# A change to a kernel

A Trainium2 kernel in raw Bass. Each change is traced through the code before it is run; then its result is given, and at the end why.

## The inputs

From the reference program:

~~~python
D_MODEL = 1024
BATCH = 1
SEQ = 512
DEPTH = 1
CHUNK = 64
EPS = 1e-6
A_HEADS = 8
A_HEAD_DIM = 64
A_WIDTH = A_HEADS * A_HEAD_DIM
A_LEFT_CHUNKS = 8
A_MAX_REL = 128
B_HEADS = 8
B_KEY_DIM = 64
B_VAL_DIM = 64
B_KWIDTH = B_HEADS * B_KEY_DIM
B_VWIDTH = B_HEADS * B_VAL_DIM
C_HEADS = 8
C_Q_RANK = 256
C_KV_RANK = 128
C_NOPE = 64
C_ROPE = 32
C_V = 64
C_WIDTH = C_HEADS * C_V
C_QBLOCK = 128
ROPE_BASE = 10000.0
N_BRANCH = 3
BRANCH_WIDTH = 512
D_FF = 4 * D_MODEL
IN_SPLIT_SIZES = (A_WIDTH, A_WIDTH, A_WIDTH,
                  B_KWIDTH, B_KWIDTH, B_VWIDTH, B_VWIDTH,
                  C_Q_RANK, C_KV_RANK, C_ROPE,
                  N_BRANCH * D_MODEL)
IN_COLS = sum(IN_SPLIT_SIZES)
DEPTH_2 = 2
HEAD_DIM = 64
N_FOX_HEADS = D_MODEL // (2 * HEAD_DIM)
N_RET_HEADS = D_MODEL // (2 * HEAD_DIM)
FOX_WIDTH = N_FOX_HEADS * HEAD_DIM
RET_WIDTH = N_RET_HEADS * HEAD_DIM
MIX_WIDTH = FOX_WIDTH + RET_WIDTH
D_FF_2 = -(-8 * D_MODEL // (3 * 128)) * 128
CONV_WIDTH = 3
def setup_inputs(seed=0):
    out = dict(first_inputs(seed))
    for name, value in second_inputs(seed + 1).items():
        if name != "x":
            out[name + "_2"] = value
    return out
def setup_inputs(seed=0):
    import zlib
    import numpy as np
    out = dict(_drawn_inputs(seed))
    spreads = {}
    factors = {'rel_bias': 8.766,
     'mla_q_norm_g': 7.885,
     'mla_kv_norm_g': 6.112,
     'forget_bias_2': 25.696,
     'conv_b_2': 8.0,
     'ple_norm_w_2': 5.489,
     'hgrn_norm_g': 6.527}
    for name, (base, spread) in spreads.items():
        noise = np.random.default_rng([zlib.crc32(name.encode()), seed]).standard_normal(out[name].shape)
        drawn = base * np.exp(spread * noise) if base else spread * noise
        out[name] = __import__('jax').numpy.asarray(drawn.astype(out[name].dtype))
    for name, factor in factors.items():
        out[name] = (out[name] * factor).astype(out[name].dtype)
    return out
~~~

## The kernel

This version passes the check below. Parts that the changes do not touch are left out, as marked.

~~~python
import numpy as np
import concourse.bass as bass
from concourse import mybir
F32 = mybir.dt.float32
F32R = mybir.dt.float32r
U32 = mybir.dt.uint32
I32 = mybir.dt.int32
ALU = mybir.AluOpType
ACT = mybir.ActivationFunctionType
AX = mybir.AxisListType
P = 128
T = 512
# ... lines 13 to 15 left out
HEADS = 8
PAIRS = HEADS // 2
HD = 64
# ... lines 19 to 27 left out
QR, KVR, NOPE, ROPE = 256, 128, 64, 32
QH = NOPE + ROPE
MASKED = -1.0e30
LEVELS = (0, 256, 128, 64, 32, 16, 8, 4, 2, 1)
LOOK = 2
N_A, N_B, N_MA, N_C, N_UP, N_MB, N_MC, N_O, N_FF = 0, 12, 28, 44, 48, 52, 68, 84, 92
# ... lines 34 to 44 left out
for _name, _n in [("one", 1), ("eps", 1), ("gn_eps", 1), ("inv_freq", 1), ("mix_g", KD), ("ffn_g", KD), ("q_g", 2), ("kv_g", 1),
                  ("hgrn_g", 1), ("lb", PAIRS), ("mid_g", KD), ("final_g", KD), ("mid_attn", KD), ("attn_w", LAYERS * KD), ("ffn_w", LAYERS * KD),
# ... lines 47 to 49 left out
def build(nc, dram, out):
# ... lines 51 to 54 left out
    def alias(name, base, shape, dt=F32, skip=0):
        return nc.alloc_sbuf_tensor_at(name, shape, dt, offset=offset[base] + skip)
# ... lines 57 to 63 left out
    y_lo = sb("y_lo", [P, 12, T], F32R)
    wa = sb("wa", [P, 8, T])
    wb = sb("wb", [P, 8, T])
    wv = sb("wv", [P, TT, T])
    qcur = sb("qcur", [P, 2, T])
    kcur = sb("kcur", [P, 2, T])
    vcur = sb("vcur", [P, TT, P])
    probs = sb("probs", [P, 2, T])
# ... lines 72 to 77 left out
    cols = sb("cols", [P, 20])
    rstd = sb("rstd", [P, T])
    c = {n: consts[:, i, :] for i, n in enumerate(CONSTS)}
    neg_max = [cols[:, 0:1], cols[:, 1:2]]
    prob_sum = [cols[:, 2:3], cols[:, 3:4]]
    inv_sum = [cols[:, 8:9], cols[:, 9:10]]
    lower, rest, ln_rest = cols[:, 4:8], cols[:, 10:14], cols[:, 16:20]
    merged_hi = alias("merged_hi", "wa", [P, KD, T], F32R)
    merged_lo = alias("merged_lo", "wb", [P, KD, T], F32R)
    positions = alias("positions", "vcur", [P, T], I32)
    tail = 8 * T * 4
    decay_tmp = alias("decay_tmp", "y_hi", [P, T], skip=tail)
    s_diag = alias("s_diag", "y_hi", [P, 2, TT, P], skip=tail)
# ... lines 91 to 97 stand in the diff
             [alias("s_ret2", "act_hi", [P, 1280]), alias("s_ret3", "act_hi", [P, 1280], skip=1280 * 4)]]
    decay_tile = [tab] + [alias(f"decay{p}", "act_lo", [P, 2, T], skip=(p - 1) * 2 * T * 4) for p in range(1, PAIRS)]
    v_ret = [vcur[:, :, :], kcur[:, 0, :].rearrange("p (t f) -> p t f", f=P)]
    s_off = (0, 512, 896, 1152)
    aug = slice(HD, HD + 2)
    padded = alias("padded", "tab", [P, T + 2])
    acc = nc.alloc_psum_tensor("acc", [P, 4, T], F32)
    sc = nc.alloc_psum_tensor("sc", [P, 2, T], F32)
    po = nc.alloc_psum_tensor("po", [P, T], F32)
    pt = nc.alloc_psum_tensor("pt", [P, T], F32)
    vstage = qcur[:, 1, :]
    rotated = wb[:, 1, :]
# ... lines 110 to 116 left out
    b_stat = [qcur[:, 0, :], qcur[:, 1, :], kcur[:, 0, :], kcur[:, 1, :]]
    lev_bank = [sc[:, 0, :], sc[:, 1, :], acc[:, 0, :], acc[:, 1, :]]
    cum_dram = nc.dram_tensor("cum_dram", (2, HEADS, T), F32).ap()
    def attn_tiles(l):
        return (y_hi, y_lo, 4) if l else (act_hi, act_lo, 0)
    def par(name, i=0, rows=P):
        first = PARAMS[name][0]
        if isinstance(i, int):
            return params[0:rows, first + i:first + i + 1]
        return params[0:rows, bass.ds(i + first, 1)]
    sems, starts = {}, {}
    def S(name, start=0):
        if name not in sems:
            sems[name] = nc.alloc_semaphore(name)
            if start:
                starts[name] = start
        assert starts.get(name, 0) == start, name
        return sems[name]
# ... lines 135 to 144 left out
    def settle(eng):
        eng.sem_inc(passed, 1)
# ... lines 147 to 149 left out
    n_levels = len(LEVELS)
    def level_bank(n, hh):
        return (po, pt)[hh][:, :] if n % 2 else sc[:, hh, :]
    def exponent_tile(n):
        return kcur[:, 1, :] if n % 2 else qcur[:, 1, :]
    def each_of_four(eng, body):
        with eng.Fori(0, 3) as i:
            body(i, False)
        body(3, True)
# ... lines 159 to 161 left out
    with block as blk:
        @blk.sync
        def _(sp):
            sp.wait_ge(started, 1)
            def load(src, layer, first, count):
# ... lines 167 to 171 left out
                if pairs:
                    with sp.Fori(0, pairs) as i:
# ... lines 174 to 200 left out
            sp.wait_ge(lo_done, N_PANELS + LOOK + 2)
        @blk.tensor
        def _(pe):
# ... lines 204 to 256 left out
            def softmax_pair(pair, scores_of, guest, shares, values=None, src=vstage, rope=None, ready=0):
# ... lines 258 to 281 left out
                at = 0
# ... lines 283 to 329 left out
            def scores_a(p):
                return lambda qt: head_scores(qt, False, True, wa[:, p, :], wa[:, p + 4, :])
            def scores_c(p):
                def scores(qt):
                    kw = (qt + 1) * P
                    cut = slice(qt * P, kw)
                    for hh in range(2):
                        rows = slice(HD * hh, HD * hh + HD)
                        nc.tensor.matmul(sc[:, hh, 0:kw], wa[rows, p, cut], wa[rows, p + 4, 0:kw],
                                         start=True, stop=False)
                    for hh in range(2):
                        at = HD * hh + ROPE * (p % 2)
                        rows = slice(at, at + ROPE)
                        nc.tensor.matmul(sc[:, hh, 0:kw], qcur[rows, p // 2, cut], kcur[rows, 0, 0:kw],
# ... lines 344 to 364 left out
            for p in range(PAIRS):
                pe.wait_ge(acc_free, N_A + 9 + p + 4)
                softmax_pair(p, scores_a(p), guest_panels(p * 4 + N_B, N_B), SHARES8, p, src=wv[:, p, :])
            pe.wait_ge(acc_free, N_MA + 4)
            pe.wait_ge(S("soft_y"), PAIRS)
            pe.wait_ge(S("b_qsilu"), PAIRS)
            def merge_group(first, base):
                def piece(i):
# ... lines 373 to 377 left out
                    if u == 2 and k == 0 and base == 4:
                        pe.wait_ge(S("b_y"), PAIRS)
# ... lines 380 to 393 left out
            with pe.Fori(0, PAIRS) as p:
                piece, at = merge_group(p * 4 + N_MA, 0), 0
                pe.wait_ge(S("b_values"), p + 1)
                transpose_values("b", p, pt, probs_t[:, 1, :])
                for v, half in enumerate(LEVELS):
                    if v:
                        pe.wait_ge(S("b_x", 1), p * 9 + (v + 1))
                        pe.wait_ge(S("b_x0"), p * 9 + v)
                    else:
                        pe.wait_ge(S("b_k"), p + 1)
                        pe.wait_ge(S("b_q"), p + 1)
                    pe.wait_ge(S("b_sfree", 1), p * n_levels + max(v, 1))
                    if v == 1:
                        pe.wait_ge(S("b_ofree", 1), p + 1)
                    n_cuts, w = (TT, P) if half == 0 else (2, 256) if half == 256 else (2, P) if half == P else (TT, HD)
                    step = P if half in (0, 256) else 2 * w
                    for t in range(n_cuts):
                        for hh in range(2):
                            rows = slice(HD * hh, HD * hh + HD)
                            if half == 0:
                                keys, queries = kcur[rows, 0, t * P:(t + 1) * P], tab[rows, 0, t * P:(t + 1) * P]
                            else:
                                q0 = 0 if half == 256 else t * w
                                keys, queries = tab[rows, v % 2, t * step:t * step + P], x_queries[rows, v % 2, q0:q0 + w]
                            last = nc.tensor.matmul(level_bank(v, hh)[:, t * w:(t + 1) * w], keys, queries,
                                                    start=True, stop=True)
                    last.then_inc(S("b_s", 1), 1)
                    for i in range(at, at + LEVEL_SHARES[v]):
                        piece(i)
                    at += LEVEL_SHARES[v]
                assert at == 24
                linear_outputs("b", p, hgrn_piece)
            pe.wait_ge(S("b_ofree", 1), PAIRS + 1)
            gemm(0, N_C, 2, KD, act_in)
            for p in range(PAIRS):
                head_mean("b_sq", p + 1, "b_mean", p, b_stat[p])
            def latent_sum(first, count):
                for k in range(first, first + count):
                    pe.wait_ge(S("c_sq"), k + 1)
                    last = nc.tensor.matmul(latent_bank[first // 2], c["ones"], wa[:, 4 + k, :],
# ... lines 434 to 436 left out
            gemm(0, N_C + 2, 1, KD, act_in)
            gemm(0, N_C + 3, 1, KD, act_in)
# ... lines 439 to 454 left out
            pe.wait_ge(S("b_rstd"), PAIRS)
# ... lines 456 to 460 left out
            for m, bank in enumerate((po, pt)):
                pe.wait_ge(S("c_qraw"), m + 1)
                nc.tensor.matmul(bank[:, :], c["rope"], qcur[:, m, :], start=True, stop=True).then_inc(S("c_rot"), 1)
# ... lines 464 to 466 left out
            for t in range(TT):
                cut = slice(t * P, (t + 1) * P)
                last = products(acc[:, t, :], (y_hi[:, 10, cut], y_lo[:, 10, cut]),
# ... lines 470 to 473 left out
            for p in range(PAIRS):
                pe.wait_ge(S("c_qr"), p // 2 + 1)
                softmax_pair(p + 4, scores_c(p), merge_group(p * 4 + N_MB, 4), SHARES6, ready=p * P)
            with pe.Fori(0, 4) as i:
                piece = merge_group(i * 4 + N_MC, 8)
                for j in range(24):
                    if j == 2 * KD:
                        pe.wait_ge(S("soft_y"), 2 * PAIRS)
# ... lines 482 to 485 left out
            with pe.Fori(0, 3) as i:
                gemm(i * 16, N_FF + 16, 8, KD, act_in)
                gemm(i * 16, N_FF + 24, 8, KD, y_in, (S("g_split"), i * 8 + 8))
            for l in range(LAYERS):
# ... lines 490 to 510 left out
                def scores_r(p):
# ... lines 512 to 515 left out
                    for u in range(8):
# ... lines 517 to 519 left out
                        nc.tensor.matmul(lev_bank[u % 4][:, 0:T - jt * P], wa[rows, p + 4, jt * P:(jt + 1) * P],
                                         wa[rows, p, jt * P:T], start=True, stop=True).then_inc(S("r_s"), 1)
                def outputs_r(p):
# ... lines 523 to 525 left out
                    for it in range(TT):
                        for jt in range(it + 1):
                            for hh in range(2):
                                rows = slice(HD * hh, HD * hh + HD)
                                at = s_off[jt] + (it - jt) * P
# ... lines 531 to 590 left out
        def _(act):
# ... lines 592 to 623 left out
            def ln_exp_table():
                nc.scalar.preload_act_table_set("natural_log_exp_and_others")
# ... lines 626 to 651 left out
            def softmax_pair(pair, guest, work=None, scale=1.0):
                unit0 = pair * 8
                def expo(u):
# ... lines 655 to 657 left out
                    nc.scalar.activation(probs[:, u % 2, 0:kw], sc[:, u % 2, 0:kw], ACT.Exp, bias=neg_max[u % 2],
# ... lines 659 to 673 left out
            def in_place(func, ready, done, k, tile, **kw):
                act.wait_ge(S(ready), k + 1)
                settle(act)
                nc.scalar.activation(tile, tile, func, **kw).then_inc(S(done), 1)
            ln_exp_table()
# ... lines 679 to 688 left out
            in_place(ACT.Exp, "b_lb", "b_lbexp", 0, lower)
            split_ahead(0, 0, N_A + 3, 6)
            for k in range(2):
                in_place(ACT.Sin, "c_angle", "c_sincos", k, sincos[:, k, :])
            ln_exp_table()
# ... lines 694 to 696 left out
            act.dma_start(tab[:, :, :], dram["bias"][0]).then_inc(S("a_bias"), 16)
            def pair_a(p, last):
                def gates_b(qt):
                    tmp = decay_tmp[:, :]
                    if qt == 3 and not last:
                        act.dma_start(tab[:, :, :], dram["bias"][p + 1]).then_inc(S("a_bias"), 16)
                    if qt == 1:
                        act.wait_ge(S("b_z"), p + 1)
                        settle(act)
                        nc.scalar.activation(tmp, tmp, ACT.Exp)
                        act.drain()
                        nc.scalar.activation(tmp, tmp, ACT.Ln, bias=par("one")).then_inc(S("b_softplus"), 1)
                    if qt == 2:
                        in_place(ACT.Exp, "b_neglog", "b_inv", p, tmp)
                    if qt == 3:
                        in_place(ACT.Ln, "b_mixed", "b_mixedlog", p, tmp)
                    if qt == 4:
                        in_place(ACT.Silu, "b_g", "b_gsilu", p, wb[:, p + 4, :])
                        nc.scalar.activation(wa[:, p, :], wa[:, p, :], ACT.Silu).then_inc(S("b_qsilu"), 1)
                        ln_exp_table()
                def weights(qt):
                    if qt < 4:
# ... lines 719 to 732 stand in the diff
                for n in range(1, n_levels):
                    h = LEVELS[n]
                    e0, e1 = halves(exponent_tile(n), h)
                    x0 = halves(tab[:, n % 2, :], h)[0]
                    act.wait_ge(S("b_d"), p * 9 + n)
                    act.wait_ge(S("b_s", 1), p * n_levels + max(n, 1))
                    nc.scalar.activation(x0, e0, ACT.Exp).then_inc(S("b_x0"), 1)
# ... lines 740 to 755 stand in the diff
            high(0, 0, N_C + LOOK)
            high(0, 0, N_C + LOOK + 1)
            for k in range(2):
                nc.scalar.copy(tab[:, k, :], sincos[:, k, :])
            act.drain().then_inc(S("c_sincos"), 1)
            def latent_square(k):
                act.wait_ge(S("c_raw"), k + 1)
                settle(act)
                nc.scalar.activation(wa[:, 4 + k, :], wv[:, k, :], ACT.Square).then_inc(S("c_sq"), 1)
            def latent_factor(k, scale):
                act.wait_ge(S("c_sum"), k + 1)
                dst = probs[:, k, :]
                nc.scalar.activation(dst, latent_bank[k], ACT.Ln, bias=par("eps"), scale=scale).then_inc(S("c_ln"), 1)
# ... lines 769 to 773 left out
            for p in range(PAIRS):
                act.wait_ge(S("b_mean"), p + 1)
                nc.scalar.activation(b_stat[p], mean_bank[p], ACT.Ln, bias=par("eps"))
            latent_factor(0, 1.0 / QR)
            for p in range(PAIRS):
# ... lines 779 to 789 left out
            evacuate_c(0, [(wa[:, h, :], acc[:, h, :], QH ** -0.5) for h in (2, 3)], "c_qn")
            high(0, 0, N_MB)
            act.wait_ge(S("b_y"), PAIRS)
            settle(act)
            evacuate_c(1, [(qcur[:, 0, :], po[:, :], 1.0)], "c_qraw")
            evacuate_c(1, [(qcur[:, 1, :], pt[:, :], 1.0)], "c_qraw")
            high(0, 0, N_MB + 1)
            evacuate_c(2, [(wa[:, 4 + h, :], acc[:, h, :], 1.0) for h in (2, 3)], "c_kn")
            act.wait_ge(S("c_kr"), 1)
            act.wait_ge(gemm_done, panel_done(N_UP + 3))
            settle(act)
# ... lines 801 to 803 left out
            with act.Fori(0, PAIRS) as p:
                def gates_and_weights(qt):
                    if qt != 3:
                        j = (0, 1, 2, 0, 3)[qt]
                        high(p * 2, p * 4, N_MB + LOOK + j, 512 if j < 2 else 1024)
                    if qt == 4:
                        for j in range(2):
                            in_place(ACT.Sigmoid, "m_z", "m_gate", p * 2 + (8 + j), tab[:, j, :])
                        ln_exp_table()
                softmax_pair(p + 4, gates_and_weights)
            def merge_c(i):
                for j in range(4):
                    high(i * 2, i * 4, N_MC + LOOK + j, 512 if j < 2 else 1024)
                    if j < 2:
                        in_place(ACT.Sigmoid, "m_z", "m_gate", i * 2 + (16 + j), probs[:, j, :])
# ... lines 819 to 822 left out
            with act.Fori(0, 4) as i:
                merge_c(i)
            ln_exp_table()
# ... lines 826 to 828 left out
            def hidden_chunk(i, last, skip=0):
                def four(ii, skip=0):
                    for j in range(4):
                        if j >= skip:
# ... lines 833 to 846 left out
            for l in range(LAYERS):
# ... lines 848 to 852 left out
                nc.scalar.activation(fl, fl, ACT.Ln, bias=par("one", rows=8)).then_inc(S("f_softplus"), 1)
                high(half, full, N_BLOCK1 + O_F + 2 + LOOK)
                act.wait_ge(S("f_cum"), l + 1)
                act.dma_start(cum_dram[0], wb[0:8, 6, :]).then_inc(S("cum_stored"), 16)
                act.dma_start(cum_dram[1], wb[0:8, 7, :]).then_inc(S("cum_stored"), 16)
# ... lines 858 to 860 left out
                def aug_rows(p):
                    act.dma_start(qcur[HD:HD + 1, :, :], cum_dram[0:1, bass.ds(p * 2, 2), :]).then_inc(S("f_aug"), 16)
                    act.dma_start(kcur[HD + 1:HD + 2, :, :], cum_dram[1:2, bass.ds(p * 2, 2), :]).then_inc(S("f_aug"), 16)
# ... lines 864 to 887 left out
                for p in range(PAIRS):
                    act.wait_ge(S("r_d"), l * 4 + (p + 1))
                    nc.scalar.activation(wb[:, p, :], wa[:, p, :], ACT.Square).then_inc(S("r_sq"), 1)
                for p in range(PAIRS):
                    act.wait_ge(S("r_var"), l * 4 + (p + 1))
                    factor(wb[:, p, :], ret_bank[p], 1.0, "gn_eps").then_inc(S("r_rstd"), 1)
# ... lines 894 to 926 left out
                for m in range(KD):
# ... lines 928 to 934 left out
                    nc.scalar.copy(wa[:, m, :], acc[:, (O_PLE + m) % 4, :]).then_inc(S("e_free"), 1)
# ... lines 936 to 956 left out
            for k in (0, 1, 6, 2, 3, 7, 4, 5):
                act.wait_ge(S("out_ready" if k < 6 else "out_ready_too"), k + 1 if k < 6 else k - 5)
                act.dma_start(out[k * P:(k + 1) * P, :], wb[:, k, :]).then_inc(S("out_stored"), 16)
            act.wait_ge(S("out_stored"), 16 * KD)
        @blk.vector
        def _(dve):
# ... lines 963 to 980 left out
            def add_to_x(layer, first, normed=None):
                def one(n, slot, i):
                    dve.wait_ge(gemm_done, panel_done(n))
                    v.tensor_tensor(x[:, i, :], x[:, i, :], acc[:, slot, :], ALU.add).then_inc(acc_free, 1)
# ... lines 985 to 992 left out
            def low_of_tile(name, k, src, hi, lo):
                dve.wait_ge(S(name + "_hi"), k + 1)
                v.tensor_tensor(lo, src, hi, ALU.subtract).then_inc(S(name + "_split"), 1)
# ... lines 996 to 999 left out
            def norm_tile(r, k, odd, gains, i0=0, dst=(act_hi, act_lo, 0)):
                if gains:
                    dve.wait_ge(S("norm_hi"), r * 8 + k + 1)
                    hi, lo = (half[:, dst[2] + k, :] for half in dst[0:2])
                    v.scalar_tensor_tensor(lo, x[:, k, :], par(gains, i0 + k), hi,
                                           ALU.mult, ALU.subtract).then_inc(S("norm_split"), 1)
# ... lines 1006 to 1012 left out
            def split_here(src, tile, done):
                v.tensor_copy(y_hi[:, tile, :], src)
                dve.drain()
                v.tensor_tensor(y_lo[:, tile, :], src, y_hi[:, tile, :], ALU.subtract).then_inc(S(done), 1)
# ... lines 1017 to 1071 left out
            lb = params[:, PARAMS["lb"][0]:PARAMS["lb"][0] + PAIRS]
            v.tensor_tensor(lower, lb, lb, ALU.subtract).then_inc(S("b_lb"), 1)
# ... lines 1074 to 1085 left out
            v.tensor_tensor(lower, lower, lower, ALU.subtract)
            dve.drain()
            v.tensor_scalar(rest, lower, -1.0, 1.0, ALU.mult, ALU.add).then_inc(S("b_rest"), 1)
            dve.wait_ge(S("norm_rstd"), 1)
            for i in range(4):
                dve.wait_ge(gemm_done, panel_done(N_A + i))
                v.scalar_tensor_tensor(wa[:, i, :], acc[:, (N_A + i) % 4, :], HD ** -0.5, rstd[:, :],
# ... lines 1093 to 1104 left out
            v.tensor_scalar(turn, ang, 1.0 / two_pi, magic, ALU.mult, ALU.add)
            dve.drain()
            v.tensor_scalar(turn, turn, magic, None, ALU.subtract)
            dve.drain()
            for part in (c1, c2, c3):
                v.scalar_tensor_tensor(ang, turn, -part, ang, ALU.mult, ALU.add)
# ... lines 1111 to 1113 left out
            v.tensor_scalar(ang, ang, 0.5 * np.pi, None, ALU.add)
# ... lines 1115 to 1117 left out
            v.tensor_tensor(ang, ang, turn, ALU.add)
            dve.drain()
            v.tensor_scalar(sincos[:, 1, :], ang, pi, -pi, ALU.min, ALU.max).then_inc(S("c_angle"), 1)
            evacuate(0, N_A + 4, 4, lambda i: wa[:, i + 4, :])
            evacuate(0, N_A + 8, 4, lambda i: wv[:, i, :])
            def pair_a(p, last):
# ... lines 1124 to 1126 left out
                def gates_b(qt):
                    n = p * 4 + N_B
                    z, key, tmp, less = wb[:, p, :], wa[:, p + 4, :], decay_tmp[:, :], kcur[:, 0, :]
# ... lines 1130 to 1133 left out
                    if qt == 2:
                        dve.wait_ge(S("b_softplus"), p + 1)
                        v.scalar_tensor_tensor(less, z, 0.0, tmp, ALU.max, ALU.add)
                        v.scalar_tensor_tensor(z, z, 0.0, tmp, ALU.min, ALU.subtract)
                        dve.drain()
                        v.tensor_scalar(tmp, z, -1.0, 40.0, ALU.mult, ALU.min).then_inc(S("b_neglog"), 1)
                    if qt == 3:
                        dve.wait_ge(S("b_inv"), p + 1)
                        v.tensor_scalar(tmp, tmp, cols[:, bass.ds(p + 4, 1)], cols[:, bass.ds(p + 10, 1)],
                                        ALU.mult, ALU.add).then_inc(S("b_mixed"), 1)
                        v.tensor_copy(key, less)
                        guest(n + 1, (N_B + 1) % 4, wa[:, p, :])
                        guest(n + 2, (N_B + 2) % 4, wv[:, p, :])
                    if qt == 4:
# ... lines 1148 to 1175 stand in the diff
                    dve.wait_ge(S("b_e"), p * 9 + n)
                    e1, q1 = halves(exponent_tile(n), h)[1], halves(wa[:, p, :], h)[1]
                    v.tensor_tensor(x_queries[:, n % 2, :].rearrange("p (b h) -> p b h", h=h), e1, q1, ALU.mult)
                    dve.drain().then_inc(S("b_x", 1), 1)
                def collect(n):
                    h = LEVELS[n]
                    dve.wait_ge(S("b_s", 1), p * n_levels + (n + 2))
                    settle(dve)
                    if h == 0:
                        ident = c["ident"].rearrange("p (o i) -> p o i", o=1).broadcast_to([P, TT, P])
                    elif h < P:
                        mask = masks[:, n - 3, :].bitcast(U32).rearrange("p (o b h) -> p o b h", o=1, h=h)
                    for hh in range(2):
                        bank = level_bank(n, hh)
                        if h == 0:
                            last = v.tensor_tensor(s_diag[:, hh, :, :], bank.rearrange("p (t i) -> p t i", i=P), ident, ALU.mult)
                        elif h == 256:
                            last = v.tensor_copy(s_256[:, hh, :, :], bank.rearrange("p (i q) -> p i q", i=2))
                        elif h == P:
                            last = v.tensor_copy(s_128[:, hh, :, :], bank[:, 0:256].rearrange("p (t i) -> p t i", i=P))
                        else:
                            dst = s_diag[:, hh, :, :].rearrange("p t (b two h) -> p t b two h", two=2, h=h)
# ... lines 1198 to 1226 stand in the diff
            evacuate(0, N_C + 1, 1, lambda i: wv[:, 1, :], "c_raw")
            def latent_normed(k, gain, factor):
                t = wv[:, k, :]
                v.scalar_tensor_tensor(t, t, gain, probs[:, factor, :], ALU.mult, ALU.mult)
                dve.drain()
                split_here(t, 8 + k, "cn_split")
            def head_norms_b(pairs):
                for p in pairs:
                    dve.wait_ge(S("b_rstd"), p + 1)
                    t = wb[:, p, :]
                    v.tensor_tensor(t, wb[:, p + 4, :], b_stat[p], ALU.mult)
# ... lines 1238 to 1242 left out
            evacuate(0, N_C + 2, 1, lambda i: wv[:, 2, :], "c_raw")
            head_norms_b((0, 1))
            evacuate(0, N_C + 3, 1, lambda i: wv[:, 3, :], "c_rotin")
# ... lines 1246 to 1250 left out
            for h in range(2):
                last = v.tensor_scalar(wa[:, h, :], acc[:, h, :], QH ** -0.5, None, ALU.mult)
# ... lines 1253 to 1260 left out
            v.tensor_tensor(key, key, turned_key, ALU.add).then_inc(S("c_kr"), 1)
            dve.wait_ge(gemm_done, panel_done(N_UP + 2))
            for h in range(2):
                last = v.tensor_copy(wa[:, 4 + h, :], acc[:, h, :])
            last.then_inc(S("c_kn"), 1)
            for m, rot in enumerate((po, pt)):
                query, turned_query = qcur[:, m, :], probs_t[:, m, :]
                dve.wait_ge(S("c_rot"), m + 2)
                settle(dve)
# ... lines 1270 to 1272 left out
                v.tensor_tensor(query, query, turned_query, ALU.add).then_inc(S("c_qr"), 1)
            def pair_c(p, last):
                def gates(qt):
                    if qt in (2, 3):
                        j = qt - 2
                        guest(p * 4 + (N_MB + j), j, tab[:, j, :], "m_z")
                softmax_pair(p + 4, p + 8, work=gates)
                for j in range(2):
                    term, total = tab[:, j, :], x[:, p * 2 + j, :]
                    dve.wait_ge(S("m_gate"), p * 2 + (9 + j))
# ... lines 1283 to 1285 left out
                    v.tensor_tensor(total, total, term, ALU.add)
            each_of_four(dve, pair_c)
            with dve.Fori(0, 4) as i:
                for b in range(2):
                    guest(i * 4 + (N_MC + b), b, probs[:, b, :], "m_z")
                for b in range(2):
                    m = i * 2 + b
                    term, total = probs[:, b, :], probs_t[:, 1, :]
                    dve.wait_ge(S("m_gate"), m + 17)
# ... lines 1295 to 1297 left out
                    v.tensor_tensor(total, x[:, m, :], term, ALU.add)
# ... lines 1299 to 1303 left out
            def hidden_chunk(i, last):
                def relu_squared(n, slot, j):
# ... lines 1306 to 1309 left out
                    v.tensor_tensor(probs[:, 0, :], probs[:, 1, :], probs[:, 1, :], ALU.mult).then_inc(S("g_h"), 1)
# ... lines 1311 to 1326 left out
            for l in range(LAYERS):
# ... lines 1328 to 1369 left out
                def pair_f(p, last):
                    def projections_r(qt):
# ... lines 1372 to 1377 left out
                        def turned(j):
# ... lines 1379 to 1383 left out
                            v.tensor_tensor(t, t, tmp, ALU.add).then_inc(S("r_rotused"), 1)
# ... lines 1385 to 1399 left out
                def decayed(p):
                    pair = l * 4 + p
                    dve.wait_ge(S("r_vt"), pair + 1)
                    v.tensor_copy(v_ret[p % 2], acc[:, 2, :].rearrange("p (t f) -> p t f", f=P)).then_inc(S("r_v"), 1)
                    dve.wait_ge(S(f"decay_loaded{p}"), l * 16 + 16)
                    for u in range(8):
                        jt, hh = divmod(u, 2)
                        w = T - jt * P
                        dve.wait_ge(S("r_s"), pair * 8 + (u + 1))
                        v.tensor_tensor(s_ret[p % 2][hh][:, s_off[jt]:s_off[jt] + w], lev_bank[u % 4][:, 0:w],
                                        decay_tile[p][:, hh, 0:w], ALU.mult).then_inc(S("r_sfree", 4), 1)
                    dve.drain().then_inc(S("r_st", 1), 1)
# ... lines 1412 to 1421 left out
                for p in range(PAIRS):
                    dve.wait_ge(S("r_mean"), l * 4 + (p + 1))
                    v.tensor_tensor(wa[:, p, :], wa[:, p, :], ret_bank[p], ALU.subtract).then_inc(S("r_d"), 1)
# ... lines 1425 to 1441 left out
                for ch, tiles in enumerate(CHUNKS2):
                    first = N_BLOCK1 + O_FFN[ch]
                    with dve.Fori(0, tiles // 2) as i:
                        for j in range(2):
# ... lines 1446 to 1453 left out
                            v.tensor_scalar(conv, padded[:, 0:T], par("conv_w", tile * 3), par("conv_b", tile),
                                            ALU.mult, ALU.add)
                            dve.drain()
                            v.scalar_tensor_tensor(conv, padded[:, 1:T + 1], par("conv_w", tile * 3 + 1), conv,
                                                   ALU.mult, ALU.add)
                            dve.drain()
                            v.scalar_tensor_tensor(conv, padded[:, 2:T + 2], par("conv_w", tile * 3 + 2), conv,
                                                   ALU.mult, ALU.add).then_inc(S("h_conv"), 1)
# ... lines 1462 to 1465 left out
                            v.tensor_tensor(probs[:, 0, :], acc[:, (slot + 1) % 4, :], probs_t[:, 1, :],
                                            ALU.mult).then_inc(acc_free, 1)
                            dve.drain().then_inc(S("h_h"), 1)
                            low_of_tile("h", tile, probs[:, 0, :], y_hi[:, y_tile, :], y_lo[:, y_tile, :])
                    add_to_x(layer, first + 2 * tiles, (l * 3 + 4, "ple_w", l * KD) if ch == 2 else None)
                    if ch == 0:
                        for k in range(2):
                            dve.wait_ge(S("e_hi"), l * 2 + (k + 1))
                            v.tensor_tensor(y_lo[:, 8 + k, :], wv[:, k, :], y_hi[:, 8 + k, :],
                                            ALU.subtract).then_inc(S("e_split"), 1)
                    done += tiles
                dve.wait_ge(S("norm_rstd"), l * 3 + 5)
                settle(dve)
                dve.wait_ge(S("e_free"), l * 8 + 8)
                settle(dve)
                norm_start()
                def gate_panel(j):
                    guest(layer + (N_BLOCK1 + O_GATE + j), (O_GATE + j) % 4, wb[:, j, :], "e_g")
                gate_panel(0)
                for j in range(KD):
                    gate = wb[:, j, :]
                    dve.wait_ge(S("e_gate"), l * 8 + (j + 1))
                    settle(dve)
                    v.tensor_tensor(gate, gate, wa[:, j, :], ALU.mult)
                    dve.drain()
                    v.tensor_tensor(x[:, j, :], x[:, j, :], gate, ALU.add)
# ... lines 1492 to 1503 left out
            for k in range(6):
                v.tensor_tensor(wb[:, k, :], wb[:, k, :], last_rstd, ALU.mult).then_inc(S("out_ready"), 1)
        @blk.gpsimd
        def _(pool):
# ... lines 1508 to 1510 left out
            def low(n, slot, width=1024):
                pool.wait_ge(hi_done, n + 1)
                for at in range(0, width, 256):
                    cut = slice(at, at + 256)
                    last = nc.gpsimd.tensor_tensor(w_lo[:, slot, cut], raw[:, slot % 2, cut], w_hi[:, slot, cut],
                                                   ALU.subtract)
                last.then_inc(lo_done, 1)
            def lows(first, count, widths=(1024,) * 4):
                with pool.Fori(0, count // 4) as i:
                    for j in range(4):
                        low(i * 4 + (first + j), (first + j) % 4, widths[(first + j) % 4])
# ... lines 1522 to 1534 stand in the diff
                    settle(pool)
                    nc.gpsimd.tensor_tensor(e0, mid, k0, ALU.subtract)
# ... lines 1537 to 1545 stand in the diff
            lows(N_O, N_PANELS + LOOK - N_O)
            pool.wait_ge(S("last_rstd"), 1)
            for k in range(6, KD):
                nc.gpsimd.tensor_tensor(wb[:, k, :], wb[:, k, :], rstd[:, :], ALU.mult).then_inc(S("out_ready_too"), 1)
def constant_arrays():
    i = np.arange(P)
    k, q = i[:, None], i[None, :]
# ... lines 1553 to 1577 left out
    decay = decay.reshape(PAIRS, 2, P, T).transpose(0, 2, 1, 3).astype(np.float32)
# ... lines 1579 to 1592 left out
def lay_out(a):
# ... lines 1594 to 1613 left out
    for l in range(LAYERS):
# ... lines 1615 to 1618 left out
        both = np.stack([feature_panels(up[:, :FF2]), feature_panels(up[:, FF2:])], 1)
        wide, narrow, at = [], [], 0
        for tiles in CHUNKS2:
            part = [both[at:at + tiles].reshape(-1, P, 1024), feature_panels(down[at * P:(at + tiles) * P])]
# ... lines 1623 to 1672 left out
~~~

## The check

Each version is built for the chip and then run in the instruction-level simulator with its race detector on. The run must end, and the outputs must be finite and agree with the reference within bounds. A version can fail by a data race, a semaphore race, a deadlock, NaN or inf, wrong values, a read of memory that it has not written, or a refusal by the build. The simulator fills memory that was never written with NaN and refuses most reads of bytes that still belong to an earlier tile. The race detector takes semaphore waits and drains, with what follows from them, as order. Queue order serves between TensorE's matmuls and transposes, except in the row-tile case below; on another engine it does not order a compute instruction's write after an earlier compute instruction's read, whatever the distance. It also counts as data races, when nothing orders them, two engines on one PSUM bank and 32-partition quadrant, reads included; two matmuls from different row tiles of one tiling mode into one bank and quadrant; and two Pool instructions in which different Q7 cores both read or both write the same 16 partitions, the cores being counted from each operand's start partition. A wait on an engine's compute instruction covers its earlier compute instructions. Most reads of SBUF or PSUM bytes last written under another tensor's name are refused, padding included.

## Change 1, to the kernel above

~~~diff
--- before.py
+++ after.py
@@ -91,7 +91,8 @@
     s_256 = alias("s_256", "y_hi", [P, 2, 2, 256], skip=tail + 2 * T * 4)
     s_128 = alias("s_128", "y_lo", [P, 2, 2, P], skip=tail)
     cums = alias("cums", "y_lo", [P, 3, T], skip=tail + T * 4)
-    resets = alias("resets", "probs", [P, 2, T])
+    key_256 = alias("key_256", "y_lo", [P, T], skip=4 * T * 4)
+    resets = x[:, 6:8, :]
     sincos = alias("sincos", "y_lo", [P, 2, T], skip=6 * T * 4)
     x_queries = alias("x_queries", "probs_t", [P, 2, T // 2])
     s_ret = [[alias("s_ret0", "y_hi", [P, 1280], skip=tail), alias("s_ret1", "y_lo", [P, 1280], skip=tail)],
@@ -719,14 +720,17 @@
                         high(p * 2, p * 4, N_B + LOOK + qt)
                 softmax_pair(p, weights, gates_b, -1.0)
             each_of_four(act, pair_a)
-            def stage_b(p, wait=True):
+            def key_b(p):
                 nc.scalar.activation(kcur[:, 0, :], wa[:, p + 4, :], ACT.Exp, scale=-1.0,
-                                     bias=cols[:, 16 + p:17 + p] if isinstance(p, int) else cols[:, bass.ds(p + 16, 1)]
-                                     ).then_inc(S("b_k"), 1)
+                                     bias=cols[:, 16 + p:17 + p]).then_inc(S("b_k"), 1)
+            def values_b(p):
                 nc.scalar.copy(probs_t[:, 1, :], wv[:, p, :]).then_inc(S("b_values"), 1)
-                if wait:
-                    act.wait_ge(S("b_s", 1), p * n_levels)
+            def queries_b(p):
                 nc.scalar.copy(tab[:, 0, :], wa[:, p, :]).then_inc(S("b_q"), 1)
+            def gates_a(p):
+                for j in range(2):
+                    in_place(ACT.Sigmoid, "m_z", "m_gate", p * 2 + j, x[:, p * 2 + j, :])
+                ln_exp_table()
             def pair_b(p, last):
                 def weights(j):
                     high(p * 2, p * 4, N_MA + LOOK + j, 512 if j < 2 else 1024)
@@ -740,16 +744,24 @@
                     cum = {256: 2, 128: 1, 64: 0}
                     src = halves(cums[:, cum[h], :], h)[1] if h in cum else e1
                     nc.scalar.activation(e1, src, ACT.Exp).then_inc(S("b_e"), 1)
+                    if n == 2 and p:
+                        gates_a(p - 1)
                     if n in (2, 3, 6, 8):
                         weights((2, 3, 6, 8).index(n))
+                    if n == 5 and not last:
+                        key_b(p + 1)
+                    if n == 6 and not last:
+                        values_b(p + 1)
                 if not last:
-                    stage_b(p + 1)
-                for j in range(2):
-                    in_place(ACT.Sigmoid, "m_z", "m_gate", p * 2 + j, x[:, p * 2 + j, :])
-                ln_exp_table()
+                    act.wait_ge(S("b_s", 1), p * n_levels + 10)
+                    queries_b(p + 1)
             act.wait_ge(S("soft_pv", 1), 4 * PAIRS + 1)
-            stage_b(0, False)
-            each_of_four(act, pair_b)
+            key_b(0)
+            values_b(0)
+            queries_b(0)
+            for p in range(PAIRS):
+                pair_b(p, p == PAIRS - 1)
+            gates_a(PAIRS - 1)
             act.wait_ge(S("b_ofree", 1), PAIRS + 1)
             for p in range(PAIRS):
                 nc.scalar.activation(b_stat[p], wb[:, p, :], ACT.Square).then_inc(S("b_sq"), 1)
@@ -1148,28 +1160,35 @@
                         dve.wait_ge(S("b_mixedlog"), p + 1)
                         v.tensor_tensor(z, z, tmp, ALU.add)
                         guest(n + 3, (N_B + 3) % 4, wb[:, p + 4, :], "b_g")
+                    if last and qt == 1:
+                        scan_b(0, 2, 256)
+                        scan_b(0, 1, 128)
+                    if last and qt == 2:
+                        key_256_b(0)
+                        chunks_b(0)
                 softmax_pair(p, p, p, gates_b, None, True)
-            each_of_four(dve, pair_a)
+            def scan_b(p, i, h):
+                for at in range(0, T, h):
+                    v.tensor_tensor_scan(cums[:, i, at:at + h], resets[:, 1, at:at + h], wb[:, p, at:at + h],
+                                         0.0, ALU.mult, ALU.add)
+            def key_256_b(p):
+                dve.drain()
+                v.scalar_tensor_tensor(key_256[:, :], cums[:, 2, :], cols[:, 16 + p:17 + p], wa[:, p + 4, :],
+                                       ALU.subtract, ALU.add)
+                dve.drain().then_inc(S("b_cum_wide"), 1)
+            def chunks_b(p):
+                v.tensor_tensor_scan(cums[:, 0, :], resets[:, 0, :], wb[:, p, :], 0.0, ALU.mult, ALU.add)
+                dve.drain()
+                v.scalar_tensor_tensor(qcur[:, 0, :], cums[:, 0, :], cols[:, 16 + p:17 + p], wa[:, p + 4, :],
+                                       ALU.subtract, ALU.add)
+                dve.drain().then_inc(S("b_cum"), 1)
             v.memset(resets[:, :, :], 1.0)
             dve.drain()
             v.memset(resets[:, 0, :].rearrange("p (b h) -> p b h", h=CHUNK)[:, :, 0:1], 0.0)
-            dve.wait_ge(S("b_qsilu"), 4)
             dve.wait_ge(S("b_lnrest"), 1)
             dve.drain()
-            def stage_b(p):
-                z, minus_log_key = wb[:, p, :], wa[:, p + 4, :]
-                log_rest = cols[:, 16 + p:17 + p] if isinstance(p, int) else cols[:, bass.ds(p + 16, 1)]
-                v.tensor_tensor_scan(cums[:, 0, :], resets[:, 0, :], z, 0.0, ALU.mult, ALU.add)
-                for i, h in ((1, 128), (2, 256)):
-                    for at in range(0, T, h):
-                        v.tensor_tensor_scan(cums[:, i, at:at + h], resets[:, 1, at:at + h], wb[:, p, at:at + h],
-                                             0.0, ALU.mult, ALU.add)
-                dve.drain()
-                v.scalar_tensor_tensor(qcur[:, 0, :], cums[:, 0, :], log_rest, minus_log_key, ALU.subtract, ALU.add)
-                dve.wait_ge(S("b_k"), p + 1)
-                settle(dve)
-                v.scalar_tensor_tensor(minus_log_key, cums[:, 2, :], log_rest, minus_log_key, ALU.subtract, ALU.add)
-                dve.drain().then_inc(S("b_cum"), 1)
+            each_of_four(dve, pair_a)
+            dve.wait_ge(S("b_qsilu"), 4)
             def pair_b(p, last):
                 def decayed(n):
                     h = LEVELS[n]
@@ -1198,29 +1217,48 @@
                             src = bank[:, 0:256].rearrange("p (t b h) -> p t b h", t=TT, h=h)
                             last = v.copy_predicated(dst[:, :, :, 1, :], mask.broadcast_to([P, TT, P // (2 * h), h]), src)
                     last.then_inc(S("b_sfree", 1), 1)
+                decayed(1)
+                if p:
+                    output_b(p - 1)
                 copy_values("b", p, pt[:, :])
-                for n in range(1, n_levels):
+                collect(0)
+                decayed(2)
+                collect(1)
+                if p:
+                    totals_a(p - 1)
+                for n in range(3, n_levels):
                     decayed(n)
                     collect(n - 1)
                     if n in (3, 6):
                         j = n // 3 - 1
                         guest(p * 4 + (N_MA + j), j, x[:, p * 2 + j, :], "m_z")
+                    if n == 4 and not last:
+                        scan_b(p + 1, 2, 256)
+                    if n == 5 and not last:
+                        scan_b(p + 1, 1, 128)
+                    if n == 7 and not last:
+                        key_256_b(p + 1)
                 dve.drain()
                 collect(n_levels - 1)
                 dve.drain().then_inc(S("b_st", 1), 1)
                 if not last:
-                    stage_b(p + 1)
+                    chunks_b(p + 1)
+            def totals_a(p):
                 for j in range(2):
                     total = x[:, p * 2 + j, :]
                     dve.wait_ge(S("m_gate"), p * 2 + (j + 1))
                     dve.wait_ge(gemm_done, panel_done(p * 4 + (N_MA + 2 + j)))
+                    settle(dve)
                     v.tensor_tensor(total, acc[:, 2 + j, :], total, ALU.mult).then_inc(acc_free, 1)
+            def output_b(p):
                 dve.wait_ge(S("b_pv"), p + 1)
                 settle(dve)
                 v.tensor_copy(wb[:, p, :], po[:, :])
                 dve.drain().then_inc(S("b_ofree", 1), 1)
-            stage_b(0)
-            each_of_four(dve, pair_b)
+            for p in range(PAIRS):
+                pair_b(p, p == PAIRS - 1)
+            output_b(PAIRS - 1)
+            totals_a(PAIRS - 1)
             for p in range(PAIRS):
                 v.scalar_tensor_tensor(wb[:, p + 4, :], wb[:, p, :], par("hgrn_g"), wb[:, p + 4, :], ALU.mult, ALU.mult)
             evacuate(0, N_C, 1, lambda i: wv[:, 0, :], "c_raw")
@@ -1522,13 +1560,14 @@
                 for n in range(first + count // 4 * 4, first + count):
                     low(n, n % 4, widths[n % 4])
             lows(0, N_MA + LOOK)
-            with pool.Fori(0, PAIRS) as p:
-                pool.wait_ge(S("b_cum"), p + 1)
-                settle(pool)
+            for p in range(PAIRS):
+                pool.wait_ge(S("b_cum_wide"), p + 1)
                 for n in range(1, n_levels):
+                    if n == 3:
+                        pool.wait_ge(S("b_cum"), p + 1)
                     h = LEVELS[n]
                     cum = cums[:, {256: 2, 128: 1}.get(h, 0), :]
-                    cum_key = wa[:, p + 4, :] if h >= P else qcur[:, 0, :]
+                    cum_key = key_256[:, :] if h >= P else qcur[:, 0, :]
                     (e0, e1), (c0, c1), k0 = halves(exponent_tile(n), h), halves(cum, h), halves(cum_key, h)[0]
                     mid = c0[:, :, h - 1:h].broadcast_to([P, T // (2 * h), h])
                     pool.wait_ge(S("b_x", 1), p * 9 + (max(n - 2, 0) + 1))
@@ -1537,9 +1576,13 @@
                     if h < HD:
                         nc.gpsimd.tensor_tensor(e1, c1, mid, ALU.subtract)
                     pool.drain().then_inc(S("b_d"), 1)
-                    if n in (2, 4, 6, 9):
-                        j = (2, 4, 6, 9).index(n)
+                    if n in (2, 4, 6):
+                        j = (2, 4, 6).index(n)
                         low(p * 4 + (N_MA + LOOK + j), (N_MA + LOOK + j) % 4, 512 if j < 2 else 1024)
+                    if n == 1 and p:
+                        m = p * 4 + (N_MA + LOOK - 1)
+                        low(m, m % 4)
+            low(N_C + LOOK - 1, (N_C + LOOK - 1) % 4)
             for n in range(N_C + LOOK, N_MB):
                 low(n, n % 4, 1024 if n <= N_UP else 512)
             lows(N_MB, N_O - N_MB, (1024, 1024, 512, 512))
~~~

### Trace

1. The hunks in order.
- Aliases: `resets` moves from `probs` to `x[:, 6:8, :]`; new `key_256` sits on `y_lo` tile 4.
- ACT helpers: `stage_b` becomes `key_b` (kcur tile 0, `b_k`), `values_b` (probs_t tile 1, `b_values`) and `queries_b` (tab tile 0, `b_q`); `gates_a` is named.
- ACT `pair_b`: gates of pair p-1 at n=2, next key at n=5, next values at n=6, next queries after a `b_s` wait; Python loop.
- DVE: scans and keys become `scan_b`, `key_256_b` (`b_cum_wide`) and `chunks_b` (`b_cum`); pair 0's run inside the last `pair_a`.
- DVE `pair_b`: `decayed(1)` first, then `output_b(p-1)`, `copy_values`, `collect(0)`, `decayed(2)`, `collect(1)`, `totals_a(p-1)`.
- Pool: loop unrolled, waits `b_cum_wide` then `b_cum` at n=3, reads `key_256`; the fourth `low` of a pair moves into the next pair.

2. `resets` on x tiles 6 and 7: who overwrites them? `guest(p * 4 + (N_MA + j), j, x[:, p * 2 + j, :], "m_z")` reaches tile 6 at p=3, n=3 and tile 7 at p=3, n=6. The last scan with tile 7 is `scan_b(3, 1, 128)` at p=2, n=5. The last with tile 6 is in `chunks_b(3)` at the end of p=2, followed by drains. Both memsets have a drain after them before the scans. `norm_tile` waits `norm_hi`, which covers ACT's split reads of x. Other early users of x lie in omitted lines. The printed lifetimes close.

3. `key_256`, y_lo tile 4 (byte skip 4*2048). A's outputs appear to take tiles 0 to 3; `sincos` takes 6 and 7, `s_128` tile 8, `cums` 9 to 11. Bytes are written under the name `key_256` by `v.scalar_tensor_tensor(key_256[:, :], ...` before `b_cum_wide`, then read by Pool under that name. Closes.

4. Can DVE overwrite `cums` or `key_256` while pair p still reads them? `scan_b(p + 1, 2, 256)` follows `decayed(4)`. `decayed(1)` waited `b_e >= p*9+1`; ACT's increment follows its own `b_d >= p*9+1` wait, so Pool's and ACT's n=1 reads of cums tile 2 are over. Tile 1 is read at n=2 and rewritten after `decayed(5)`. `key_256` has Pool readers at n=1 and 2 and is rewritten at n=7. `chunks_b(p + 1)` follows `decayed(9)`, which covers all Pool reads of cums tile 0 and qcur tile 0. Closes.

5. Pool's early start: for p=0, n=1 it writes kcur tile 1 and for n=2 qcur tile 1, possibly during the last `pair_a`. A's values use `src=wv[:, p, :]`, not `vstage`, and `less` is kcur tile 0. For p=1, n=1 it waits `b_x >= 10`; start 1 plus nine increments gives 10, so the n=9 exponent tile is consumed. Closes.

6. The moved `low`. For p=1, m = 4+28+2-1 = 33, which was p=0, j=3: 28+2+3 = 33, slot 1. The tail calls 45, which was p=3's last. Pool reaches panel 33 after p=1, n=1, needing `b_cum_wide` 2 (DVE p=0, n=7) and `b_x` 10. No wait of pair 0 printed for DVE names panel 33. No cycle appears.

7. ACT's early staging. `key_b(p + 1)` overwrites kcur tile 0 at n=5, after `b_s >= 10p+5`; with start 1 that means levels 0 to 3 are done, and only level 0 reads those keys. `values_b(p + 1)` at n=6 follows levels 0 to 4, so pair p's transposes have read probs_t tile 1. `queries_b(p + 1)` waits 10p+10, levels 0 to 8 done; level 8 is the last reader of tab tile 0. Closes.

8. `output_b` and `totals_a`. `b_ofree` is raised four times, 1+4 = 5 = PAIRS+1. PE's v=1 wait `b_ofree >= p+1` needs `output_b(p-1)`, which precedes `collect(0)` and depends on `b_pv >= p`, already owed by pair p-1. `totals_a(p-1)` waits `m_gate` from ACT's n=2, whose inputs exist. `acc_free` keeps its order: totals of p-1 before guests of p. The shares in `LEVEL_SHARES` are omitted, so how early the u=2 pieces come cannot be counted.

9. The new place of `copy_values("b", p, pt[:, :])`. PE at the pair's start runs `transpose_values("b", p, pt, probs_t[:, 1, :])` into pt. DVE later reads pt in `copy_values`. PE then writes pt again at level 1, since `level_bank` gives `(po, pt)[hh]` for odd n. What holds level 1 until DVE has read the values?
- `b_x >= p*9+2`: raised by `dve.drain().then_inc(S("b_x", 1), 1)` in `decayed(1)`. Before the change `copy_values` stood ahead of `decayed(1)`, so this covered the read. Now `decayed(1)` stands ahead of `copy_values`, so it does not.
- `b_x0 >= p*9+1`: raised by ACT at n=1, after `b_d` and `b_s`; neither follows `copy_values(p)`.
- `b_sfree >= p*10+max(1,1) = 10p+1`: start 1 plus ten per earlier pair, met by `collect(9)` of pair p-1. `collect(0)` of this pair would be 10p+2, which only v=2 asks for.
- `b_ofree >= p+1`: met at p=0 by the start value, and at p>=1 by `output_b(p-1)`, issued before `copy_values`.

10. Is there a path through the pieces between level 0 and level 1? DVE raises no `acc_free` between `copy_values(p)` and `totals_a(p-1)`, or for p=0 the guest at n=3, both of which follow `collect(1)`; that needs level 1's `b_s`. A level 0 piece waiting on those would deadlock, so pieces cannot supply the order. ACT and Pool wait on nothing raised by `copy_values(p)` in their printed loops before n=1's work. The bodies of `transpose_values` and `copy_values` are omitted; PE's transpose is issued before the copy and the printed level loop holds no wait for it.

11. Concretely at p=0: DVE finishes `decayed(1)` and sets `b_x` to 2. PE, with level 0 done, may issue the level 1 matmul into pt rows 0 to 127 while DVE is still copying the transposed values from that bank. The Trainium skill's PSUM page says TensorE write against VectorE read on one bank and quadrant is a collision, to be guarded by semaphore. It recurs for p=1 to 3: level 1 is released by `output_b(p-1)`, with `copy_values(p)` still to come.

12. Weighing: the lifetimes of `resets`, `key_256`, `cums`, the ACT staging and the Pool reordering all close in print. The one gap is pt, read by `copy_values` and rewritten by PE's level 1 matmul, whose four waits can all be met before the read is done. It needs no rare schedule for a detector that judges by order, and arises in the first pair. The forecast is a data race on pt between VectorE and TensorE, with the omitted helper bodies as the remaining doubt.

Verdict before the run: it fails with a data race (chance of passing: 17 in 100).

### Result

The version failed with a data race.

~~~text
PsumBankConflict: PSUM bank conflict (core 0): PE WRITE(pt) and the earlier DVE READ(pt) both use PSUM bank 7, partitions 0-31, and nothing orders them: the earlier instruction is DVE instruction #248 and engine PE is only synchronized with DVE instructions through #247.
Prior Instruction I-12603 : DVE TensorCopy wait:S[b_vt]>=1 out=[dt.float32@vcur_set:[[512, 128], [1, 512]]] in=[dt.float32@pt_set:[[512, 128], [1, 512]]]  update:S[b_v]++1
Current Instruction I-1538 :  PE Matmult out=[dt.float32@pt_set:[[512, 128], [1, 256]]] in=[dt.float32@x_queries_59_set+33024:[[512, 64], [1, 256]], dt.float32@tab_set+66048:[[1024, 64], [1, 128]]] start_tensor_calc=True stop_tensor_calc=True tile_size=(64, 128) tile_position=(64, 0) 
~~~

## Trying a fix

Steps 9 to 11 found this. DVE #248 is the TensorCopy of `copy_values`, reading pt (bank 7) and raising `b_v`; PE, synchronized only through #247, is the level 1 Matmult, tile_position (64, 0). `collect(0)` follows the copy in every pair, so its `b_sfree` count 10p+2 supplies the order.

~~~diff
--- before.py
+++ after.py
@@ -407,4 +407,5 @@
                     if v == 1:
                         pe.wait_ge(S("b_ofree", 1), p + 1)
+                        pe.wait_ge(S("b_sfree", 1), p * n_levels + 2)
                     n_cuts, w = (TT, P) if half == 0 else (2, 256) if half == 256 else (2, P) if half == P else (TT, HD)
                     step = P if half in (0, 256) else 2 * w
~~~

The new wait is met only by `collect(0)` of pair p, which follows `copy_values` on VectorE in all four pairs. `collect(0)` needs only level 0's `b_s`, and its predecessors need `b_pv` and the transposes, all issued by TensorE before the wait, so no cycle arises. The count is 1 + 10p + 1, the same that level 2 uses. The main risk is a second fault behind the first, in the early staging or in omitted helpers. Chance of passing: 77 in 100.

The patched version passed the check.

The run confirms that the added wait orders level 1 after the copy and that no other fault shows in the check; the patched version was not run on a chip. It over-orders: the wait for `collect(0)` also holds level 1 until the level 0 banks are collected, and gives up that overlap. Moving `copy_values` ahead of `decayed(1)` would let the `b_x` wait cover the copy again, with `decayed(1)` then held behind the transposes; the message also shows that the copy itself raises `b_v`, so a wait on that semaphore could order level 1 after the copy without waiting for `collect(0)`. The move was not run.

## Why change 1 failed

The deciding rule, from the check's account of banks and the Trainium skill's PSUM page, is that a TensorE write and a VectorE read of one bank and quadrant need a semaphore between them. Before the change `copy_values` stood ahead of `decayed(1)`, so PE's `b_x` wait covered the copy as well. On a chip an overlap raises `PSUM_COLLISION` and can spoil the values; how often it would overlap is not run.

The trace in hindsight. The forecast was right. Step 9 decided it by testing all four waits before level 1 against the new place of `copy_values`; step 10 ruled out the merge pieces as a hidden order, and step 11 named the pair of accesses that the message reports, at p = 0. Steps 2, 3, 8 and 10 leaned partly on left-out lines: early users of `x`, the tiles that A's outputs take, `LEVEL_SHARES` and the helper bodies. The message settles the helper doubt, since nothing hidden orders level 1 after the copy. The patched version passes with one added wait and shows no second fault in the check. The recurrence at p = 1 to 3 was not reached by the failing run.

To carry over. When the reader of a bank, or of any other memory, is moved behind an instruction whose semaphore the next writer on another engine waits on, recheck each wait of that writer: one that covered the read only by queue position no longer does.
